# A change to a kernel

A Trainium2 kernel in Tile. Each change is traced through the code before it is run; then its result is given, and at the end why.

## The inputs

From the reference program:

~~~python
D_MODEL = 2048
BATCH = 1
SEQ = 256
DEPTH = 1
CHUNK = 64
Q_BLOCK = 128
FOX_HEADS = 8
FOX_HEAD_DIM = 128
FOX_WIDTH = FOX_HEADS * FOX_HEAD_DIM
CONV_WIDTH = 1024
CONV_K = 3
N_BRANCHES = 2
PLE_DIM = 256
N_GROUPS = 4
EXPERTS_PER_GROUP = 8
N_EXPERTS = N_GROUPS * EXPERTS_PER_GROUP
TOP_K_IN_GROUP = 2
EXPERT_FF = 512
NORM_EPS = 1e-6
IN_COLS = 3 * FOX_WIDTH + FOX_HEADS + 3 * CONV_WIDTH + N_BRANCHES * D_MODEL
kernel_name = "hybrid_fox_shortconv_hiermoe_block"
_drawn_inputs = setup_inputs
def setup_inputs(seed: int = 0) -> dict:
    key = jax.random.key(seed)
    ks = jax.random.split(key, 20)
    f32 = jnp.float32
    D, L = D_MODEL, DEPTH
    nrm = lambda k, shape, fan_in: jax.random.normal(k, shape, f32) * (fan_in ** -0.5)
    gain = lambda k, shape: 1.0 + 0.01 * jax.random.normal(k, shape, f32)
    return {
        "x": jax.random.normal(ks[0], (BATCH, SEQ, D), f32),
        "p": jax.random.normal(ks[1], (DEPTH, BATCH, SEQ, PLE_DIM), f32),
        "g_mix": gain(ks[2], (L, D)),
        "w_in": nrm(ks[3], (L, D, IN_COLS), D),
        "b_f": jax.random.uniform(ks[4], (L, FOX_HEADS), f32, 1.0, 4.0),
        "conv_w": nrm(ks[5], (L, CONV_K, CONV_WIDTH), CONV_K),
        "w_branch_a": nrm(ks[6], (L, FOX_WIDTH, D), FOX_WIDTH),
        "w_branch_b": nrm(ks[7], (L, CONV_WIDTH, D), CONV_WIDTH),
        "w_out": nrm(ks[8], (L, D, D), D),
        "g_ffn": gain(ks[9], (L, D)),
        "w_router_group": nrm(ks[10], (L, D, N_GROUPS), D),
        "b_router_group": 0.01 * jax.random.normal(ks[11], (L, N_GROUPS), f32),
        "w_router_expert": nrm(ks[12], (L, D, N_EXPERTS), D),
        "b_router_expert": 0.01 * jax.random.normal(ks[13], (L, N_EXPERTS), f32),
        "w_gate_up": nrm(ks[14], (L, N_EXPERTS, D, 2 * EXPERT_FF), D),
        "w_down": nrm(ks[15], (L, N_EXPERTS, EXPERT_FF, D), EXPERT_FF),
        "g_ple": gain(ks[16], (L, D)),
        "w_ple_gate": nrm(ks[17], (L, D, D), D),
        "w_ple_proj": nrm(ks[18], (L, PLE_DIM, D), PLE_DIM),
        "g_final": gain(ks[19], (D,)),
    }
def setup_inputs(seed=0):
    import zlib
    import numpy as np
    out = dict(_drawn_inputs(seed))
    spreads = {}
    factors = {'g_mix': 3.024,
     'g_ffn': 4.388,
     'b_router_group': 6.888,
     'b_router_expert': 8.0,
     'g_ple': 8.0,
     'g_final': 5.838}
    for name, (base, spread) in spreads.items():
        noise = np.random.default_rng([zlib.crc32(name.encode()), seed]).standard_normal(out[name].shape)
        drawn = base * np.exp(spread * noise) if base else spread * noise
        out[name] = __import__('jax').numpy.asarray(drawn.astype(out[name].dtype))
    for name, factor in factors.items():
        out[name] = (out[name] * factor).astype(out[name].dtype)
    return out
~~~

## The kernel

This version passes the check below.

~~~python
from contextlib import ExitStack
import concourse.bass as bass
import concourse.tile as tile
from concourse import mybir
from concourse._compat import with_exitstack
F32 = mybir.dt.float32
FR = mybir.dt.float32r
BF = mybir.dt.bfloat16
I32 = mybir.dt.int32
U32 = mybir.dt.uint32
AF = mybir.ActivationFunctionType
OP = mybir.AluOpType
AX = mybir.AxisListType
P = 128
T = 256
NT = 2
D = 2048
KD = D // P
H = 8
FW = 1024
CW = 1024
NG = 4
EPG = 8
NE = 32
FF = 512
PD = 256
CAP = 32
EPS = 1e-6
BIG = 1024.0
NEG = -1.0e30
LOOK = 3
@with_exitstack
def block_kernel(
    ctx: ExitStack,
    tc: tile.TileContext,
    x, p, g_mix, w_in, b_f, conv_w, w_branch_a, w_branch_b, w_out, g_ffn,
    w_router_group, b_router_group, w_router_expert, b_router_expert,
    w_gate_up, w_down, g_ple, w_ple_gate, w_ple_proj, g_final, out,
):
    nc = tc.nc
    V, S, G, PE, SY = nc.vector, nc.scalar, nc.gpsimd, nc.tensor, nc.sync
    const = ctx.enter_context(tc.tile_pool(name="const", bufs=1))
    small = ctx.enter_context(tc.tile_pool(name="small", bufs=2))
    blocks = ctx.enter_context(tc.tile_pool(name="blocks", bufs=1))
    ev = ctx.enter_context(tc.tile_pool(name="ev", bufs=2))
    dram = ctx.enter_context(tc.tile_pool(name="dram", bufs=1, space=bass.MemoryType.DRAM))
    psum = ctx.enter_context(tc.tile_pool(name="psum", bufs=4, space=bass.MemoryType.PSUM))
    ctx.enter_context(tc.manual_schedule())
    uid = [0]
    def nm(s):
        uid[0] += 1
        return f"{s}_{uid[0]}"
    def acc():
        return psum.tile([P, 512], F32, name=nm("acc"), tag="acc")
    def tmp():
        return psum.tile([P, 512], F32, name=nm("tmp"), tag="tmp")
    def blk(b, shape, dt=F32):
        return blocks.tile(shape, dt, name=nm(f"b{b}"), tag=f"b{b}")
    xs = [blk(21 + t, [P, D]) for t in range(NT)]
    xr = x.rearrange("o (t p) d -> p (o t) d", p=P)
    def load_x(c):
        for t in range(NT):
            SY.dma_start(out=xs[t][:, c * 512:(c + 1) * 512], in_=xr[:, t, c * 512:(c + 1) * 512])
    gp = ev.tile([72, P], F32, name="gp", tag="pt")
    SY.dma_start(out=gp[0:16, :], in_=g_mix.rearrange("o (c p) -> (o c) p", p=P))
    S.dma_start(out=gp[16:32, :], in_=g_ffn.rearrange("o (c p) -> (o c) p", p=P))
    S.dma_start(out=gp[32:48, :], in_=g_ple.rearrange("o (c p) -> (o c) p", p=P))
    S.dma_start(out=gp[48:72, :], in_=conv_w.rearrange("o j (c p) -> (o j c) p", p=P))
    load_x(0)
    jp = ev.tile([P, P], I32, name="jp", tag="lg")
    G.iota(jp, pattern=[[1, P]], base=0, channel_multiplier=-1)
    ident = const.tile([P, P], F32, name="ident")
    V.tensor_scalar(ident, jp, 0.0, None, op0=OP.is_equal)
    bfb = const.tile([P, H], F32, name="bfb")
    rb = const.tile([P, NG + NE], F32, name="rb")
    wr = small.tile([P, KD, NG + NE], F32, name="wr", tag="wr", bufs=1)
    gps = tmp()
    PE.transpose(gps[:, 0:72], gp, ident[0:72, 0:72])
    gc = const.tile([P, 72], F32, name="gc")
    V.tensor_copy(gc, gps[:, 0:72])
    ntri = const.tile([P, T], F32, name="ntri")
    V.tensor_scalar(ntri[:, 0:P], jp, 0.0, -1.0, op0=OP.is_ge, op1=OP.mult)
    V.memset(ntri[:, P:T], -1.0)
    mask = const.tile([P, P], F32, name="mask")
    V.tensor_scalar(mask, jp, 0.0, NEG, op0=OP.is_gt, op1=OP.mult)
    strib = const.tile([P, P], BF, name="strib")
    V.tensor_scalar(strib, jp, 0.0, None, op0=OP.is_gt)
    onesb = const.tile([P, P], BF, name="onesb")
    V.memset(onesb, 1.0)
    iof = const.tile([P, NE], F32, name="iof")
    G.iota(iof, pattern=[[1, NE]], base=0, channel_multiplier=0, allow_small_or_imprecise_dtypes=True)
    iob = const.tile([P, CAP], F32, name="iob")
    V.tensor_scalar(iob, iof[:, 0:CAP], -BIG, None, op0=OP.add)
    LG = const.tile([P, NT, 8], F32, name="LG")
    V.memset(LG, NEG)
    def rms(dst, parts):
        n = parts.shape[-1]
        ms = small.tile([P, NT], F32, name=nm("ms"), tag="ms")
        V.reduce_sum(ms, parts, axis=AX.X)
        V.tensor_scalar(ms, ms, 1.0 / D, EPS, op0=OP.mult, op1=OP.add)
        sq = small.tile([P, NT], F32, name=nm("sq"), tag="sq")
        S.activation(sq, ms, AF.Sqrt)
        V.reciprocal(dst, sq)
        t1 = small.tile([P, NT], F32, name=nm("t1"), tag="t1")
        V.tensor_mul(t1, dst, dst)
        V.tensor_mul(t1, t1, ms)
        V.tensor_scalar(t1, t1, -0.5, 1.5, op0=OP.mult, op1=OP.add)
        V.tensor_mul(dst, dst, t1)
    def split(h, l, src, scale=None):
        if scale is None:
            S.activation(h, src, AF.Copy)
            V.tensor_sub(l, src, h.bitcast(F32))
        else:
            S.activation(h, src, AF.Copy, scale=scale)
            V.scalar_tensor_tensor(l, src, scale, h.bitcast(F32), op0=OP.mult, op1=OP.subtract)
    fillers = []
    def pump(n=1):
        while n > 0 and fillers:
            try:
                next(fillers[0])
                n -= 1
            except StopIteration:
                fillers.pop(0)
    def drain():
        while fillers:
            pump()
    def rotate(lst):
        lst.append(lst.pop(0))
        return lst[-1]
    Y4 = 23
    EARLY = [23, 1, 2, 3, 8, 9, 10, 11, 12, 13, 20]
    free = EARLY + [18, 19, 14, 15, 16, 17, 5, 6, 7, 0]
    def rot_blk(shape):
        return blk(rotate(free), shape)
    def retire(*bs):
        for b in bs:
            free.remove(b)
    class Experts:
        def __init__(self, alloc):
            self.alloc = alloc
            self.q = []
            self.n = 0
        def load_to(self, n):
            while self.n < min(n, 12 * NE):
                e, c = divmod(self.n, 12)
                if c < 8:
                    wt = self.alloc([P, 2, 2 * FF])
                    SY.dma_start(out=wt, in_=w_gate_up[0, e, 2 * c * P:(2 * c + 2) * P, :].rearrange(
                        "(k p) n -> p k n", p=P))
                else:
                    wt = self.alloc([P, D])
                    SY.dma_start(out=wt, in_=w_down[0, e, (c - 8) * P:(c - 7) * P, :])
                self.q.append(wt)
                self.n += 1
        def get(self, n):
            self.load_to(n + 1)
            return self.q.pop(0)
    ex1 = Experts(rot_blk)
    class Gemm:
        def __init__(self, spool, load):
            self.sp = spool
            self.load = load
            self.halves = []
            self.ns = 0
            self.nl = 0
            self.i = 0
            self.cur = {}
            self.look = LOOK
        def add(self, src, col, n, ks, acts, evac, before=None):
            cell = {}
            for k in range(0, ks, 2):
                self.halves.append((src, col, n, ks, k, acts, evac, before, cell))
        def load_to(self, j):
            while self.nl < min(j, len(self.halves)):
                src, col, n, ks, k, acts, evac, before, cell = self.halves[self.nl]
                kt = 4 if n > 256 else 8
                if k % kt == 0:
                    w = self.load([P, kt, n])
                    SY.dma_start(out=w, in_=src[0, k * P:(k + kt) * P, col:col + n].rearrange(
                        "(k p) n -> p k n", p=P))
                    cell[k] = w
                self.nl += 1
        def split_to(self, j):
            self.load_to(j)
            while self.ns < min(j, len(self.halves)):
                src, col, n, ks, k, acts, evac, before, cell = self.halves[self.ns]
                kt = 4 if n > 256 else 8
                w = cell[k - k % kt]
                sb = self.sp([P, 2, 2, n])
                split(sb[:, 0], sb[:, 1], w[:, k % kt:k % kt + 2, :])
                self.cur[self.ns] = sb
                self.ns += 1
        def run(self, upto=None, per=1):
            end = len(self.halves) if upto is None else upto
            while self.i < end:
                i = self.i
                src, col, n, ks, k, acts, evac, before, cell = self.halves[i]
                self.split_to(i + 1)
                if k == 0:
                    if before:
                        before()
                    cell["ps"] = [acc() for _ in range(NT)]
                self.split_to(i + 1 + self.look)
                sb = self.cur.pop(i)
                for kk in range(2):
                    for t in range(NT):
                        ah, al = acts(k + kk, t)
                        o = cell["ps"][t][:, 0:n]
                        PE.matmul(o, ah, sb[:, 0, kk, :], start=(k + kk == 0), stop=False)
                        PE.matmul(o, ah, sb[:, 1, kk, :], start=False, stop=False)
                        PE.matmul(o, al, sb[:, 0, kk, :], start=False, stop=(k + kk == ks - 1))
                if k + 2 == ks:
                    evac(cell["ps"])
                self.i += 1
                if src is w_out and 20 in RING and self.nl >= len(self.halves) - 34:
                    RING.remove(20)
                if src is w_out and self.i % 3 == 0:
                    ex1.load_to(min(ex1.n + 1, len(EARLY)))
                pump(per)
    def pairs(h, l):
        return lambda k, t: (h[:, k, t * P:(t + 1) * P], l[:, k, t * P:(t + 1) * P])
    HT_H, HT_L = (0, 1), (2, 3)
    MG = ((4, 5), (6, 7))
    RING = [18, 19, 20]
    SPLIT = [14, 15, 16, 17]
    def ring(shape):
        return blk(rotate(RING), shape)
    def sblk(shape):
        return blk(rotate(SPLIT), shape, FR)
    r1 = const.tile([P, NT], F32, name="r1")
    rq = const.tile([P, NT], F32, name="rq")
    r2 = const.tile([P, NT], F32, name="r2")
    ss1 = const.tile([P, NT, 4], F32, name="ss1")
    ss2 = const.tile([P, NT, 5], F32, name="ss2")
    rps = None
    if True:
        hTh = [blk(b, [P, 8, T], FR) for b in HT_H]
        hTl = [blk(b, [P, 8, T], FR) for b in HT_L]
        def hact(k, t):
            sl = slice(t * P, (t + 1) * P)
            return hTh[k // 8][:, k % 8, sl], hTl[k // 8][:, k % 8, sl]
        g = Gemm(sblk, ring)
        def make_h(c4):
            for c in range(4 * c4, 4 * c4 + 4, 2):
                pv = tmp().rearrange("p (c t) -> p c t", c=2)
                for cc in range(2):
                    for t in range(NT):
                        PE.transpose(pv[:, cc, t * P:(t + 1) * P], xs[t][:, (c + cc) * P:(c + cc + 1) * P], ident)
                for cc in range(2):
                    split(hTh[c // 8][:, c % 8 + cc, :], hTl[c // 8][:, c % 8 + cc, :], pv[:, cc, :], gc[:, c + cc:c + cc + 1])
        qT = blk(4, [P, H, T])
        kT = blk(5, [P, H, T])
        vs = blk(6, [P, NT, FW])
        fs = small.tile([P, NT, H], F32, name="fs", tag="fs", bufs=1)
        ath = blk(8, [P, H, T], FR)
        atl = blk(9, [P, H, T], FR)
        bmh = blk(10, [P, H, T], FR)
        bml = blk(11, [P, H, T], FR)
        def norm1():
            for t in range(NT):
                for c in range(4):
                    jk = ev.tile([P, 512], F32, name=nm("jk"), tag="lg")
                    S.activation(jk, xs[t][:, c * 512:(c + 1) * 512], AF.Square, accum_out=ss1[:, t, c:c + 1])
                    if c % 2:
                        yield
            rms(r1, ss1)
            V.tensor_scalar(rq, r1, float(P) ** -0.5, None, op0=OP.mult)
            yield
        def late_loads():
            for _ in range(6):
                yield
            SY.dma_start(out=bfb, in_=b_f.broadcast_to([P, H]))
            SY.dma_start(out=rb[:, 0:NG], in_=b_router_group.broadcast_to([P, NG]))
            SY.dma_start(out=rb[:, NG:], in_=b_router_expert.broadcast_to([P, NE]))
            SY.dma_start(out=wr[:, :, 0:NG], in_=w_router_group.rearrange("o (k p) c -> p (o k) c", p=P))
            SY.dma_start(out=wr[:, :, NG:], in_=w_router_expert.rearrange("o (k p) c -> p (o k) c", p=P))
            yield
        fillers.append(norm1())
        fillers.append(late_loads())
        def scaled(dst, ps, r, n=512):
            S.activation(dst[:, 0, :], ps[0][:, 0:n], AF.Copy, scale=r[:, 0:1])
            V.tensor_scalar(dst[:, 1, :], ps[1][:, 0:n], r[:, 1:2], None, op0=OP.mult)
        def qk_evac(dst, j, r):
            def f(ps):
                sbt = blk(12, [P, NT, 512])
                scaled(sbt, ps, r)
                def gen():
                    yield
                    for t in range(NT):
                        pt = tmp().rearrange("p (h t) -> p h t", h=4)
                        for h in range(4):
                            PE.transpose(pt[:, h, :], sbt[:, t, h * P:(h + 1) * P], ident)
                        V.tensor_copy(dst[:, 4 * j:4 * j + 4, t * P:(t + 1) * P], pt)
                        yield
                fillers.append(gen())
            return f
        for j in range(2):
            g.add(w_in, j * 512, 512, KD, hact, qk_evac(qT, j, rq))
        for j in range(2):
            g.add(w_in, FW + j * 512, 512, KD, hact, qk_evac(kT, j, r1))
        def attention():
            z = fs
            ab = small.tile([P, NT, H], F32, name="ab", tag="ab", bufs=1)
            V.tensor_scalar(ab, z, -1.0, None, op0=OP.mult)
            V.tensor_tensor(ab, ab, z, op=OP.max)
            yield
            S.activation(ab, ab, AF.Exp, scale=-1.0)
            yield
            yield
            S.activation(ab, ab, AF.Ln, bias=1.0)
            lf = small.tile([P, NT, H], F32, name="lf", tag="lf", bufs=1)
            V.scalar_tensor_tensor(lf, z, 0.0, ab, op0=OP.min, op1=OP.subtract)
            yield
            yield
            cp = tmp()
            PE.matmul(cp[:, 0:H], ntri[:, 0:P], lf[:, 0, :], start=True, stop=True)
            PE.matmul(cp[:, H:2 * H], ntri[:, P:T], lf[:, 0, :], start=True, stop=False)
            PE.matmul(cp[:, H:2 * H], ntri[:, 0:P], lf[:, 1, :], start=False, stop=True)
            cs = small.tile([P, NT, H], F32, name="cs", tag="cs", bufs=1)
            V.tensor_scalar(cs, cp[:, 0:2 * H].rearrange("p (t h) -> p t h", t=NT), -1.0, None, op0=OP.mult)
            yield
            ncB = blk(7, [P, H, T])
            crow = dram.tile([H, T], F32, name="crow")
            ct = tmp()
            PE.matmul(ct[0:H, 0:T], lf[:, 0, :], ntri, start=True, stop=False)
            PE.matmul(ct[0:H, P:T], lf[:, 1, :], ntri[:, 0:P], start=False, stop=True)
            cts = ev.tile([H, T], F32, name="cts", tag="pt")
            V.tensor_copy(cts, ct[0:H, 0:T])
            G.dma_start(out=crow, in_=cts)
            G.dma_start(out=ncB, in_=crow.rearrange("h t -> (h t)").rearrange("(o n) -> o n", o=1).broadcast_to(
                [P, H * T]).rearrange("p (h t) -> p h t", h=H))
            for _ in range(4):
                yield
            for h4 in range(0, H, 4):
                V.tensor_add(ncB[:, h4:h4 + 4, P:T], ncB[:, h4:h4 + 4, P:T],
                             mask[:, None, :].to_broadcast([P, 4, P]))
                yield
            def logits(h):
                pl = tmp()
                PE.matmul(pl[:, 0:P], qT[:, h, 0:P], kT[:, h, 0:P], start=True, stop=True)
                PE.matmul(pl[:, P:P + T], qT[:, h, P:T], kT[:, h, :], start=True, stop=True)
                lg = ev.tile([P, 384], F32, name=nm("lg"), tag="lg")
                V.scalar_tensor_tensor(lg[:, 0:P], pl[:, 0:P], cs[:, 0, h:h + 1], ncB[:, h, 0:P],
                                       op0=OP.add, op1=OP.add)
                V.tensor_add(lg[:, 0:P], lg[:, 0:P], mask)
                V.scalar_tensor_tensor(lg[:, P:384], pl[:, P:384], cs[:, 1, h:h + 1], ncB[:, h, :],
                                       op0=OP.add, op1=OP.add)
                m = small.tile([P, 4], F32, name=nm("m"), tag="m")
                V.reduce_max(m[:, 0:1], lg[:, 0:P], axis=AX.X, negate=True)
                V.reduce_max(m[:, 1:2], lg[:, P:384], axis=AX.X, negate=True)
                S.activation(lg[:, 0:P], lg[:, 0:P], AF.Exp, bias=m[:, 0:1], accum_out=m[:, 2:3])
                S.activation(lg[:, P:384], lg[:, P:384], AF.Exp, bias=m[:, 1:2], accum_out=m[:, 3:4])
                V.reciprocal(m[:, 2:4], m[:, 2:4])
                V.tensor_scalar(lg[:, 0:P], lg[:, 0:P], m[:, 2:3], None, op0=OP.mult)
                V.tensor_scalar(lg[:, P:384], lg[:, P:384], m[:, 3:4], None, op0=OP.mult)
                return lg
            def ptrans(lg):
                pt = tmp()
                for i in range(3):
                    PE.transpose(pt[:, i * P:(i + 1) * P], lg[:, i * P:(i + 1) * P], ident)
                ptb = ev.tile([P, 384], F32, name=nm("pt"), tag="pt")
                S.activation(ptb, pt[:, 0:384], AF.Copy)
                return ptb
            def pv(h, ptb):
                po = tmp()
                PE.matmul(po[:, 0:T], vs[:, 0, h * P:(h + 1) * P], ptb[:, 0:T], start=True, stop=False)
                PE.matmul(po[:, P:T], vs[:, 1, h * P:(h + 1) * P], ptb[:, T:384], start=False, stop=True)
                split(ath[:, h, :], atl[:, h, :], po[:, 0:T])
            lgs, pts = {}, {}
            for s in range(H + 2):
                if s < H:
                    lgs[s] = logits(s)
                    yield
                if 0 <= s - 1 < H:
                    pts[s - 1] = ptrans(lgs.pop(s - 1))
                    yield
                if s >= 2:
                    pv(s - 2, pts.pop(s - 2))
                    yield
        def v_evac(j):
            def f(ps):
                n = 344 if j < 2 else 336
                for t in range(NT):
                    o = vs[:, t, j * 344:j * 344 + n]
                    if t == 0:
                        S.activation(o, ps[t][:, 0:n], AF.Copy, scale=r1[:, t:t + 1])
                    else:
                        V.tensor_scalar(o, ps[t][:, 0:n], r1[:, t:t + 1], None, op0=OP.mult)
                    if j == 2:
                        V.scalar_tensor_tensor(fs[:, t, :], ps[t][:, n:344], r1[:, t:t + 1], bfb,
                                               op0=OP.mult, op1=OP.add)
                if j == 2:
                    fillers.append(attention())
            return f
        for j in range(3):
            g.add(w_in, 2 * FW + j * 344, 344, KD, hact, v_evac(j))
        U0 = 3 * FW + H
        B0 = U0 + CW
        C0 = B0 + CW
        GA = C0 + CW
        GB = GA + D
        conv = {}
        def u_evac(j):
            def f(ps):
                ub = blk(12, [P, 2, NT, 512])
                scaled(ub[:, 0], ps, r1)
                conv["u"] = ub
            return f
        def cg_evac(j):
            def f(ps):
                us = conv["u"][:, 0]
                for t in range(NT):
                    V.scalar_tensor_tensor(us[:, t, :], ps[t], r1[:, t:t + 1], us[:, t, :],
                                           op0=OP.mult, op1=OP.mult)
                zy = blk(13, [P, 2, 4, T])
                zT, yT = zy[:, 0], zy[:, 1]
                conv["y"] = yT
                def gen():
                    yield
                    for t in range(NT):
                        pt = tmp().rearrange("p (h t) -> p h t", h=4)
                        for h in range(4):
                            PE.transpose(pt[:, h, :], us[:, t, h * P:(h + 1) * P], ident)
                        S.activation(zT[:, :, t * P:(t + 1) * P], pt, AF.Copy)
                        yield
                    for c in range(4):
                        w = [gc[:, 48 + 8 * k + 4 * j + c:49 + 8 * k + 4 * j + c] for k in range(3)]
                        V.tensor_scalar(yT[:, c, :], zT[:, c, :], w[2], None, op0=OP.mult)
                        V.scalar_tensor_tensor(yT[:, c, 1:T], zT[:, c, 0:T - 1], w[1], yT[:, c, 1:T],
                                               op0=OP.mult, op1=OP.add)
                        V.scalar_tensor_tensor(yT[:, c, 2:T], zT[:, c, 0:T - 2], w[0], yT[:, c, 2:T],
                                               op0=OP.mult, op1=OP.add)
                        if c % 2:
                            yield
                fillers.insert(0, gen())
            return f
        def bg_evac(j):
            def f(ps):
                sbt = conv["u"][:, 1]
                scaled(sbt, ps, r1)
                yT = conv["y"]
                def gen():
                    yield
                    for t in range(NT):
                        pt = tmp().rearrange("p (h t) -> p h t", h=4)
                        for h in range(4):
                            PE.transpose(pt[:, h, :], sbt[:, t, h * P:(h + 1) * P], ident)
                        sl = slice(t * P, (t + 1) * P)
                        V.tensor_mul(yT[:, :, sl], pt, yT[:, :, sl])
                        split(bmh[:, 4 * j:4 * j + 4, sl], bml[:, 4 * j:4 * j + 4, sl], yT[:, :, sl])
                        yield
                fillers.insert(0, gen())
            return f
        for j in range(2):
            g.add(w_in, U0 + j * 512, 512, KD, hact, u_evac(j))
            g.add(w_in, C0 + j * 512, 512, KD, hact, cg_evac(j))
            g.add(w_in, B0 + j * 512, 512, KD, hact, bg_evac(j))
        merged = {}
        sig = {}
        def gate_evac(which):
            def f(ps):
                if which == "a":
                    sig["t"] = blk(12, [P, 2, NT, 512])
                sg = sig["t"][:, "ab".index(which)]
                for t in range(NT):
                    S.activation(sg[:, t, :], ps[t], AF.Sigmoid, scale=r1[:, t:t + 1])
                sig[which] = sg
            return f
        def a_evac(ps):
            sg = sig["a"]
            for t in range(NT):
                V.tensor_mul(sg[:, t, :], ps[t], sg[:, t, :])
        def b_evac(n):
            def f(ps):
                sa, sb_ = sig["a"], sig["b"]
                for t in range(NT):
                    V.tensor_mul(sb_[:, t, :], ps[t], sb_[:, t, :])
                    V.tensor_add(sa[:, t, :], sa[:, t, :], sb_[:, t, :])
                def gen():
                    yield
                    for t in range(NT):
                        pt = tmp().rearrange("p (h t) -> p h t", h=4)
                        for h in range(4):
                            PE.transpose(pt[:, h, :], sa[:, t, h * P:(h + 1) * P], ident)
                        mh, ml = merged[n // 2]
                        c0 = 4 * (n % 2)
                        split(mh[:, c0:c0 + 4, t * P:(t + 1) * P], ml[:, c0:c0 + 4, t * P:(t + 1) * P], pt)
                        yield
                fillers.insert(0, gen())
            return f
        def alloc_merged():
            drain()
            for i, bb in enumerate(MG):
                merged[i] = tuple(blk(b, [P, H, T], FR) for b in bb)
        aact = pairs(ath, atl)
        bact = pairs(bmh, bml)
        for n in range(4):
            g.add(w_in, GA + n * 512, 512, KD, hact, gate_evac("a"))
            g.add(w_in, GB + n * 512, 512, KD, hact, gate_evac("b"))
            g.add(w_branch_a, n * 512, 512, H, aact, a_evac, alloc_merged if n == 0 else None)
            g.add(w_branch_b, n * 512, 512, H, bact, b_evac(n))
        def mact(k, t):
            mh, ml = merged[k // 8]
            return mh[:, k % 8, t * P:(t + 1) * P], ml[:, k % 8, t * P:(t + 1) * P]
        x1g = {}
        def o_evac(n, col, w):
            def f(ps):
                if n == 4:
                    dum = small.tile([P, 1], F32, name=nm("dum"), tag="dum", bufs=1)
                    S.activation(dum, ss1[:, 0, 0:1], AF.Sqrt)
                sl = slice(col, col + w)
                for t in range(NT):
                    V.tensor_add(xs[t][:, sl], ps[t][:, 0:w], xs[t][:, sl])
                for t in range(NT):
                    jk = ev.tile([P, 512], F32, name=nm("jk"), tag="lg")
                    S.activation(jk[:, 0:w], xs[t][:, sl], AF.Square, accum_out=ss2[:, t, n:n + 1])
                def gen():
                    nonlocal rps
                    if n == 0:
                        rps = tmp()
                        x1g["t"] = blk(0, [P, 2, 4, T])
                    nch, c0 = w // P, col // P
                    xg_ = x1g["t"][:, n % 2, 0:nch]
                    if n < 3:
                        yield
                    for t in range(NT):
                        pt = tmp().rearrange("p (h t) -> p h t", h=4)[:, 0:nch]
                        for h in range(nch):
                            PE.transpose(pt[:, h, :], xs[t][:, (c0 + h) * P:(c0 + h + 1) * P], ident)
                        V.tensor_mul(xg_[:, :, t * P:(t + 1) * P], pt,
                                     gc[:, 16 + c0:16 + c0 + nch].unsqueeze(2).to_broadcast([P, nch, P]))
                        yield
                    for h in range(nch):
                        k = c0 + h
                        PE.matmul(rps[0:NG + NE, 0:T], wr[:, k, :], xg_[:, h, :], start=(k == 0), stop=(k == KD - 1))
                        if h % 2:
                            yield
                fillers.append(gen())
            return f
        for n in range(4):
            if n < 3:
                g.add(w_out, n * 512, 512, KD, mact, o_evac(n, n * 512, 512))
            else:
                for h in range(2):
                    g.add(w_out, n * 512 + h * 256, 256, KD, mact, o_evac(n + h, n * 512 + h * 256, 256))
        g.look = 0
        for c in range(4):
            g.load_to(2 * c + 1)
            if c < 3:
                load_x(c + 1)
            make_h(c)
            if c:
                g.run(2 * c, 0)
            g.split_to(2 * c + 2)
        g.look = LOOK
        pump(3)
        g.run(7, 0)
        pump(3)
        g.run()
        drain()
        rms(r2, ss2)
        lT = ev.tile([NG + NE, T], F32, name="lT", tag="pt")
        V.tensor_copy(lT, rps[0:NG + NE, 0:T])
        pr = tmp()
        for t in range(NT):
            PE.transpose(pr[:, t * 36:(t + 1) * 36], lT[:, t * P:(t + 1) * P], ident[0:36, 0:36])
        LE = small.tile([P, NT, NE], F32, name="LE", tag="LE", bufs=1)
        for t in range(NT):
            V.scalar_tensor_tensor(LG[:, t, 0:NG], pr[:, t * 36:t * 36 + NG], r2[:, t:t + 1], rb[:, 0:NG],
                                   op0=OP.mult, op1=OP.add)
            V.scalar_tensor_tensor(LE[:, t, :], pr[:, t * 36 + NG:(t + 1) * 36], r2[:, t:t + 1], rb[:, NG:],
                                   op0=OP.mult, op1=OP.add)
    gm8 = small.tile([P, NT, 8], F32, name="gm8", tag="gm8", bufs=1)
    gi8 = small.tile([P, NT, 8], U32, name="gi8", tag="gi8", bufs=1)
    for t in range(NT):
        V.max(gm8[:, t, :], LG[:, t, :])
        V.max_index(gi8[:, t, :], gm8[:, t, :], LG[:, t, :])
    gif = small.tile([P, NT, 1], F32, name="gif", tag="gif", bufs=1)
    V.tensor_copy(gif, gi8[:, :, 0:1])
    pen = small.tile([P, NT, NG], F32, name="pen", tag="pen", bufs=1)
    V.tensor_tensor(pen, iof[:, None, 0:NG].to_broadcast([P, NT, NG]), gif.to_broadcast([P, NT, NG]),
                    op=OP.not_equal)
    for t in range(NT):
        lv = LE[:, t, :].rearrange("p (g e) -> p g e", g=NG)
        V.scalar_tensor_tensor(lv, pen[:, t, :].unsqueeze(2).to_broadcast([P, NG, EPG]), NEG, lv,
                               op0=OP.mult, op1=OP.add)
    v8 = small.tile([P, NT, 8], F32, name="v8", tag="v8", bufs=1)
    i8 = small.tile([P, NT, 8], U32, name="i8", tag="i8", bufs=1)
    for t in range(NT):
        V.max(v8[:, t, :], LE[:, t, :])
        V.max_index(i8[:, t, :], v8[:, t, :], LE[:, t, :])
    i2 = small.tile([P, NT, 2], F32, name="i2", tag="i2", bufs=1)
    V.tensor_copy(i2, i8[:, :, 0:2])
    M1 = small.tile([P, NT, NE], F32, name="M1", tag="M1", bufs=1)
    M2 = small.tile([P, NT, NE], F32, name="M2", tag="M2", bufs=1)
    Mb = small.tile([P, NT, NE], BF, name="Mb", tag="Mb", bufs=1)
    for k, M in ((0, M1), (1, M2)):
        V.tensor_tensor(M, iof[:, None, :].to_broadcast([P, NT, NE]),
                        i2[:, :, k:k + 1].to_broadcast([P, NT, NE]), op=OP.is_equal)
    V.tensor_add(Mb, M1, M2)
    pp_ = tmp()
    PE.matmul(pp_[:, 0:NE], strib, Mb[:, 0, :], start=True, stop=True)
    PE.matmul(pp_[:, NE:2 * NE], onesb, Mb[:, 0, :], start=True, stop=False)
    PE.matmul(pp_[:, NE:2 * NE], strib, Mb[:, 1, :], start=False, stop=True)
    pos = const.tile([P, NT, NE], F32, name="pos")
    V.scalar_tensor_tensor(pos, Mb, -BIG, pp_[:, 0:2 * NE].rearrange("p (t e) -> p t e", t=NT),
                           op0=OP.mult, op1=OP.add)
    nri = const.tile([P, 1], I32, name="nri")
    def counts():
        cn = tmp()
        for t in range(NT):
            PE.matmul(cn[:, 0:NE], onesb, Mb[:, t, :], start=(t == 0), stop=(t == 1))
        mx = small.tile([P, 1], F32, name="mx", tag="mx", bufs=1)
        V.reduce_max(mx, cn[:, 0:NE], axis=AX.X)
        ge = small.tile([P, 8], F32, name="ge", tag="ge", bufs=1)
        V.tensor_scalar(ge, iof[:, 0:8], float(CAP), mx[:, 0:1], op0=OP.mult, op1=OP.is_lt)
        nrf = small.tile([P, 1], F32, name="nrf", tag="nrf", bufs=1)
        V.reduce_sum(nrf, ge, axis=AX.X)
        V.tensor_copy(nri, nrf)
    iob4 = iob[:, None, :].to_broadcast([P, 4, CAP])
    Wt = const.tile([P, NT, NE], F32, name="Wt")
    def weights():
        gm = small.tile([P, NT], F32, name="gm", tag="gm", bufs=1)
        V.tensor_scalar(gm, gm8[:, :, 0], -1.0, None, op0=OP.mult)
        vm = small.tile([P, NT], F32, name="vm", tag="vm", bufs=1)
        V.tensor_scalar(vm, v8[:, :, 0], -1.0, None, op0=OP.mult)
        sm = small.tile([P, NT, 2], F32, name="sm", tag="sm", bufs=1)
        eg = small.tile([P, NT, 8], F32, name="eg", tag="eg", bufs=1)
        ee = small.tile([P, NT, NE], F32, name="ee", tag="ee", bufs=1)
        pk = small.tile([P, NT, 2], F32, name="pk", tag="pk", bufs=1)
        for t in range(NT):
            S.activation(eg[:, t, :], LG[:, t, :], AF.Exp, bias=gm[:, t:t + 1], accum_out=sm[:, t, 0:1])
            S.activation(ee[:, t, :], LE[:, t, :], AF.Exp, bias=vm[:, t:t + 1], accum_out=sm[:, t, 1:2])
            S.activation(pk[:, t, :], v8[:, t, 0:2], AF.Exp, bias=vm[:, t:t + 1])
        V.reciprocal(sm, sm)
        V.tensor_tensor(pk, pk, sm[:, :, 1:2].to_broadcast([P, NT, 2]), op=OP.mult)
        den = small.tile([P, NT, 1], F32, name="den", tag="den", bufs=1)
        V.reduce_sum(den, pk, axis=AX.X)
        V.reciprocal(den, den)
        V.tensor_tensor(pk, pk, sm[:, :, 0:1].to_broadcast([P, NT, 2]), op=OP.mult)
        V.tensor_tensor(pk, pk, den.to_broadcast([P, NT, 2]), op=OP.mult)
        for t in range(NT):
            V.tensor_scalar(Wt[:, t, :], M1[:, t, :], pk[:, t, 0:1], None, op0=OP.mult)
            V.scalar_tensor_tensor(Wt[:, t, :], M2[:, t, :], pk[:, t, 1:2], Wt[:, t, :], op0=OP.mult, op1=OP.add)
    x2 = [None, None]
    def quad_sel(q):
        SS = ev.tile([P, 2, NT, 4, CAP], F32, name=nm("SS"), tag="lg")
        for t in range(NT):
            for e in range(4):
                V.tensor_scalar(SS[:, 1, t, e, :], iob, pos[:, t, 4 * q + e:4 * q + e + 1], r2[:, t:t + 1],
                                op0=OP.is_equal, op1=OP.mult)
        return SS
    def gather(xg, Sr, c4):
        ps = tmp().rearrange("p (c s) -> p c s", c=4)
        for c in range(4):
            k = 4 * c4 + c
            for t in range(NT):
                PE.matmul(ps[:, c, :], xs[t][:, k * P:(k + 1) * P], Sr[:, t].rearrange("p e s -> p (e s)"),
                          start=(t == 0), stop=(t == 1))
        V.tensor_mul(xg[:, 4 * c4:4 * c4 + 4, :], ps,
                     gc[:, 16 + 4 * c4:20 + 4 * c4].unsqueeze(2).to_broadcast([P, 4, P]))
    def quad_wsel(Sq, SwT, q):
        ps = tmp()
        for t in range(NT):
            V.tensor_tensor(Sq[:, t], pos[:, t, 4 * q:4 * q + 4].unsqueeze(2).to_broadcast([P, 4, CAP]), iob4,
                            op=OP.is_equal)
            V.tensor_tensor(Sq[:, t], Sq[:, t], Wt[:, t, 4 * q:4 * q + 4].unsqueeze(2).to_broadcast([P, 4, CAP]),
                            op=OP.mult)
            PE.transpose(ps[:, t * P:(t + 1) * P], Sq[:, t].rearrange("p e s -> p (e s)"), ident)
        V.tensor_copy(SwT, ps[:, 0:T])
        return SwT
    def gate_up(e, i, xg, c, gu, ex):
        wt = ex.get(12 * e + c)
        for kk in range(2):
            k = 2 * c + kk
            wv = wt[:, kk, :].rearrange("p (a b) -> p a b", a=2)
            for j in range(4):
                PE.matmul(gu[32 * j:32 * j + 32, 0:2 * P], xg[:, k, CAP * i:CAP * i + CAP],
                          wv[:, :, P * j:P * j + P], start=(k == 0), stop=(k == KD - 1), tile_position=(0, 32 * j))
    def hidden(gu):
        hh = ev.tile([P, 2, P], F32, name=nm("hh"), tag="pt")
        sg, hT = hh[:, 0], hh[:, 1]
        S.activation(sg, gu[:, 0:P], AF.Sigmoid)
        V.tensor_mul(sg, gu[:, 0:P], sg)
        V.tensor_mul(sg, gu[:, P:2 * P], sg)
        ph = tmp()
        PE.transpose(ph[:, 0:P], sg, ident)
        S.activation(hT, ph[:, 0:P], AF.Copy)
        return hT
    def down(e, i, hT, y4, ex):
        py = [acc(), acc()]
        for f in range(4):
            wt = ex.get(12 * e + 8 + f)
            for c in range(4):
                PE.matmul(py[c % 2][32 * c:32 * c + 32, :], hT[:, 32 * f:32 * f + 32], wt[:, 512 * c:512 * c + 512],
                          start=(f == 0), stop=(f == 3), tile_position=(0, 32 * c))
        for c in range(4):
            o = y4[CAP * i:CAP * i + CAP, 512 * c:512 * c + 512]
            if c % 2 == 0:
                S.activation(o, py[0][32 * c:32 * c + 32, :], AF.Copy)
            else:
                V.tensor_copy(o, py[1][32 * c:32 * c + 32, :])
    def combine(SwT, y4, base, extra=None):
        for c in range(4):
            sl = slice(512 * c, 512 * c + 512)
            for t in range(NT):
                ps = acc()
                PE.matmul(ps, SwT[:, t * P:(t + 1) * P], y4[:, sl], start=True, stop=True)
                V.tensor_add(x2[t][:, sl], ps, base[t][:, sl])
            if extra:
                extra(c)
    ss3 = const.tile([P, NT, 4], F32, name="ss3")
    ss4 = const.tile([P, NT, 5], F32, name="ss4")
    r3 = const.tile([P, NT], F32, name="r3")
    r4 = const.tile([P, NT], F32, name="r4")
    ppl = []
    tail = {}
    def ple_load():
        retire(12, 13)
        psb = blk(13, [P, NT, PD])
        SY.dma_start(out=psb, in_=p.rearrange("l o (t p) c -> p (l o t) c", p=P))
        tail["psb"] = psb
    def ple_proj():
        pTt = small.tile([P, 2, T], F32, name="pTt", tag="wr", bufs=1)
        for t in range(NT):
            pt = tmp()
            for c in range(2):
                PE.transpose(pt[:, c * P:(c + 1) * P], tail["psb"][:, t, c * P:(c + 1) * P], ident)
            V.tensor_copy(pTt[:, :, t * P:(t + 1) * P], pt[:, 0:2 * P].rearrange("p (c t) -> p c t", c=2))
        ws = []
        for c in range(2):
            wt = rot_blk([P, D])
            SY.dma_start(out=wt, in_=w_ple_proj[0, c * P:(c + 1) * P, :])
            ws.append(wt)
        for t in range(NT):
            ppl.append(blk(12 + t, [P, D]))
            for n in range(4):
                ps = acc()
                for c in range(2):
                    PE.matmul(ps, pTt[:, c, t * P:(t + 1) * P], ws[c][:, 512 * n:512 * n + 512],
                              start=(c == 0), stop=(c == 1))
                S.activation(ppl[t][:, 512 * n:512 * n + 512], ps, AF.Copy)
    def y4_tile(ex, initial):
        if initial:
            ex.load_to(12)
            retire(Y4)
        return blk(Y4, [P, D])
    def experts(ex, first, extra=None):
        for q in range(8):
            SS = quad_sel(q)
            Sq, Sr = SS[:, 0], SS[:, 1]
            xg = blk(4, [P, KD, P])
            y4 = None
            SwT = None
            for i in range(4):
                e = 4 * q + i
                if first and e == 1:
                    ex.load_to(len(free) + 1)
                    retire(0, 1)
                if first and e == 27:
                    ple_load()
                if first and e == 30:
                    retire(14, 15, 16, 17, 5, 6, 18, 19, 20)
                gu = acc()
                for c in range(8):
                    if i == 0 and c % 2 == 0:
                        gather(xg, Sr, c // 2)
                    gate_up(e, i, xg, c, gu, ex)
                hT = hidden(gu)
                if first and q == 7 and i == 1:
                    ple_proj()
                if y4 is None:
                    y4 = y4_tile(ex, first and q == 0)
                down(e, i, hT, y4, ex)
                if i == 0:
                    if first and q == 0:
                        counts()
                        weights()
                    SwT = quad_wsel(Sq, SS[:, 1].rearrange("p t e s -> p (t e s)"), q)
            if first and q == 0:
                x2[:] = [blk(t, [P, D]) for t in range(NT)]
                combine(SwT, y4, xs)
            else:
                combine(SwT, y4, x2, extra if first and q == 7 else None)
    xT = {}
    def xact(k, t):
        xh, xl = xT[k // 8]
        return xh[:, k % 8, t * P:(t + 1) * P], xl[:, k % 8, t * P:(t + 1) * P]
    PG = [2, 3, 8, 9, 10, 11, 7]
    g2 = Gemm(sblk, lambda sh: blk(rotate(PG), sh))
    def p_evac(n, col, w):
        def f(ps):
            if n == 0:
                drain()
            sl = slice(col, col + w)
            sgs = []
            for t in range(NT):
                sg = ev.tile([P, 512], F32, name=nm("sgp"), tag="lg")[:, 0:w]
                S.activation(sg, ps[t][:, 0:w], AF.Sigmoid, scale=r3[:, t:t + 1])
                sgs.append(sg)
            if n == 4:
                dum = small.tile([P, 1], F32, name=nm("dum"), tag="dum", bufs=1)
                S.activation(dum, ss3[:, 0, 0:1], AF.Sqrt)
            for t in range(NT):
                V.tensor_mul(sgs[t], sgs[t], ppl[t][:, sl])
                V.tensor_add(x2[t][:, sl], x2[t][:, sl], sgs[t])
                S.activation(sgs[t], x2[t][:, sl], AF.Square, accum_out=ss4[:, t, n:n + 1])
            for t in range(NT):
                V.tensor_mul(x2[t][:, sl], x2[t][:, sl], tail["gfb"][:, sl])
        return f
    for n in range(4):
        if n < 3:
            g2.add(w_ple_gate, n * 512, 512, KD, xact, p_evac(n, n * 512, 512))
        else:
            for h in range(2):
                g2.add(w_ple_gate, n * 512 + h * 256, 256, KD, xact, p_evac(n + h, n * 512 + h * 256, 256))
    def before_loop(c):
        if c == 0:
            g2.load_to(6)
        if c < 3:
            g2.split_to(c + 1)
    experts(ex1, True, before_loop)
    tail["gfb"] = blk(6, [P, D])
    S.dma_start(out=tail["gfb"], in_=g_final.rearrange("(o d) -> o d", o=1).broadcast_to([P, D]))
    nr = nc.values_load(nri[0:1, 0:1], min_val=1, max_val=8)
    with tc.For_i(1, nr, 1):
        V.tensor_scalar(pos, pos, -float(CAP), None, op0=OP.add)
        experts(Experts(ring), False)
    PG += RING
    for i in range(2):
        xT[i] = (blk((4, Y4)[i], [P, 8, T], FR), blk(21 + i, [P, 8, T], FR))
    def ple_in(c4):
        for c in range(4 * c4, 4 * c4 + 4, 2):
            pv = tmp().rearrange("p (c t) -> p c t", c=2)
            for cc in range(2):
                for t in range(NT):
                    PE.transpose(pv[:, cc, t * P:(t + 1) * P], x2[t][:, (c + cc) * P:(c + cc + 1) * P], ident)
            for cc in range(2):
                xh, xl = xT[(c + cc) // 8]
                split(xh[:, (c + cc) % 8, :], xl[:, (c + cc) % 8, :], pv[:, cc, :], gc[:, 32 + c + cc:33 + c + cc])
    def norm3():
        for c4 in range(4):
            for t in range(NT):
                sl = slice(c4 * 512, (c4 + 1) * 512)
                jk = ev.tile([P, 512], F32, name=nm("jk"), tag="lg")
                S.activation(jk, x2[t][:, sl], AF.Square, accum_out=ss3[:, t, c4:c4 + 1])
                yield
        rms(r3, ss3)
        yield
    fillers.append(norm3())
    for c4 in range(4):
        ple_in(c4)
        if c4:
            g2.run(2 * c4, 2 if c4 < 3 else 1)
    g2.run()
    rms(r4, ss4)
    orr = out.rearrange("o (t p) d -> p (o t) d", p=P)
    for h in range(4):
        for t in range(NT):
            sl = slice(h * 512, (h + 1) * 512)
            if t == 0:
                S.activation(x2[t][:, sl], x2[t][:, sl], AF.Copy, scale=r4[:, t:t + 1])
            else:
                V.tensor_scalar(x2[t][:, sl], x2[t][:, sl], r4[:, t:t + 1], None, op0=OP.mult)
            SY.dma_start(out=orr[:, t, sl], in_=x2[t][:, sl])
_INS = ["x", "p", "g_mix", "w_in", "b_f", "conv_w", "w_branch_a", "w_branch_b", "w_out", "g_ffn",
        "w_router_group", "b_router_group", "w_router_expert", "b_router_expert",
        "w_gate_up", "w_down", "g_ple", "w_ple_gate", "w_ple_proj", "g_final"]
def kernel(**inputs):
    import numpy as _np
    import concourse.bacc as _bacc
    import concourse.tile as _tile
    from concourse import mybir as _mybir
    from concourse.bass_utils import run_bass_kernel_spmd as _run
    nc = _bacc.Bacc("TRN2", target_bir_lowering=False, num_devices=1)
    arrays, args = {}, []
    for name in _INS:
        a = _np.ascontiguousarray(inputs[name])
        arrays[f"in_{name}_dram"] = a
        args.append(nc.dram_tensor(f"in_{name}_dram", a.shape, _mybir.dt.from_np(a.dtype), kind="ExternalInput").ap())
    args.append(nc.dram_tensor("out_0_dram", (1, T, D), _mybir.dt.float32, kind="ExternalOutput").ap())
    with _tile.TileContext(nc) as tc:
        block_kernel(tc, *args)
    r = _run(nc, [arrays], core_ids=[0])
    return r.results[0]["out_0_dram"]
~~~

## The check

Each version is built for the chip and then run in the instruction-level simulator with its race detector on. The run must end, and the outputs must be finite and agree with the reference within bounds. A version can fail by a data race, a semaphore race, a deadlock, NaN or inf, wrong values, a read of memory that it has not written, or a refusal by the build. The simulator fills memory that was never written with NaN and refuses most reads of bytes that still belong to an earlier tile. Tile gives a tile its slot at its first write; tiles of one tag take their slots in the order in which the code first writes them, while other ready work may be reordered; a deadlock over slots is found when the kernel is built.

## Change 1, to the kernel above

~~~diff
--- before.py
+++ after.py
@@ -700,15 +700,12 @@
                 S.activation(o, py[0][32 * c:32 * c + 32, :], AF.Copy)
             else:
                 V.tensor_copy(o, py[1][32 * c:32 * c + 32, :])
-    def combine(SwT, y4, base, extra=None):
-        for c in range(4):
-            sl = slice(512 * c, 512 * c + 512)
-            for t in range(NT):
-                ps = acc()
-                PE.matmul(ps, SwT[:, t * P:(t + 1) * P], y4[:, sl], start=True, stop=True)
-                V.tensor_add(x2[t][:, sl], ps, base[t][:, sl])
-            if extra:
-                extra(c)
+    def combine(SwT, y4, base, c):
+        sl = slice(512 * c, 512 * c + 512)
+        for t in range(NT):
+            ps = acc()
+            PE.matmul(ps, SwT[:, t * P:(t + 1) * P], y4[:, sl], start=True, stop=True)
+            V.tensor_add(x2[t][:, sl], ps, base[t][:, sl])
     ss3 = const.tile([P, NT, 4], F32, name="ss3")
     ss4 = const.tile([P, NT, 5], F32, name="ss4")
     r3 = const.tile([P, NT], F32, name="r3")
@@ -740,12 +737,12 @@
                     PE.matmul(ps, pTt[:, c, t * P:(t + 1) * P], ws[c][:, 512 * n:512 * n + 512],
                               start=(c == 0), stop=(c == 1))
                 S.activation(ppl[t][:, 512 * n:512 * n + 512], ps, AF.Copy)
-    def y4_tile(ex, initial):
+    def y4_tile(ex, yb, initial):
         if initial:
             ex.load_to(12)
             retire(Y4)
-        return blk(Y4, [P, D])
-    def experts(ex, first, extra=None):
+        return blk(yb, [P, D])
+    def experts(ex, first, yb):
         for q in range(8):
             SS = quad_sel(q)
             Sq, Sr = SS[:, 0], SS[:, 1]
@@ -770,7 +767,7 @@
                 if first and q == 7 and i == 1:
                     ple_proj()
                 if y4 is None:
-                    y4 = y4_tile(ex, first and q == 0)
+                    y4 = y4_tile(ex, yb, first and q == 0)
                 down(e, i, hT, y4, ex)
                 if i == 0:
                     if first and q == 0:
@@ -779,9 +776,10 @@
                     SwT = quad_wsel(Sq, SS[:, 1].rearrange("p t e s -> p (t e s)"), q)
             if first and q == 0:
                 x2[:] = [blk(t, [P, D]) for t in range(NT)]
-                combine(SwT, y4, xs)
-            else:
-                combine(SwT, y4, x2, extra if first and q == 7 else None)
+            if first and q == 7:
+                return SwT, y4
+            for c in range(4):
+                combine(SwT, y4, xs if first and q == 0 else x2, c)
     xT = {}
     def xact(k, t):
         xh, xl = xT[k // 8]
@@ -814,21 +812,17 @@
         else:
             for h in range(2):
                 g2.add(w_ple_gate, n * 512 + h * 256, 256, KD, xact, p_evac(n + h, n * 512 + h * 256, 256))
-    def before_loop(c):
-        if c == 0:
-            g2.load_to(6)
-        if c < 3:
-            g2.split_to(c + 1)
-    experts(ex1, True, before_loop)
+    SwT7, y7 = experts(ex1, True, Y4)
+    g2.load_to(2)
     tail["gfb"] = blk(6, [P, D])
     S.dma_start(out=tail["gfb"], in_=g_final.rearrange("(o d) -> o d", o=1).broadcast_to([P, D]))
     nr = nc.values_load(nri[0:1, 0:1], min_val=1, max_val=8)
     with tc.For_i(1, nr, 1):
         V.tensor_scalar(pos, pos, -float(CAP), None, op0=OP.add)
-        experts(Experts(ring), False)
+        experts(Experts(ring), False, 14)
     PG += RING
     for i in range(2):
-        xT[i] = (blk((4, Y4)[i], [P, 8, T], FR), blk(21 + i, [P, 8, T], FR))
+        xT[i] = (blk((4, 5)[i], [P, 8, T], FR), blk(21 + i, [P, 8, T], FR))
     def ple_in(c4):
         for c in range(4 * c4, 4 * c4 + 4, 2):
             pv = tmp().rearrange("p (c t) -> p c t", c=2)
@@ -848,10 +842,14 @@
         rms(r3, ss3)
         yield
     fillers.append(norm3())
+    combine(SwT7, y7, x2, 0)
     for c4 in range(4):
+        if c4 < 3:
+            combine(SwT7, y7, x2, c4 + 1)
+        g2.split_to(2 * c4 + 2)
         ple_in(c4)
         if c4:
-            g2.run(2 * c4, 2 if c4 < 3 else 1)
+            g2.run(2 * c4, 2)
     g2.run()
     rms(r4, ss4)
     orr = out.rearrange("o (t p) d -> p (o t) d", p=P)
~~~

### Trace

1. The diff, in order.
   - `combine` now takes one column chunk `c` and loses its `extra` callback. It touches tag `acc`, `x2`, `SwT` and `y4`.
   - `y4_tile` and `experts` take a block number `yb`: 23 in the first pass, 14 in the loop.
   - The first pass returns `SwT, y4` at q=7 without combining. Other quads loop over c themselves.
   - `before_loop` goes. `g2.load_to(2)` alone comes before the loop.
   - `xT[0][0]` stays in b4, and `xT[1][0]` moves from b23 to b5.
   - After the loop, `combine(SwT7, y7, x2, c)` is interleaved with `g2.split_to`, `ple_in` and `g2.run(2 * c4, 2)`.

2. Names. `extra` no longer occurs, and both `experts` calls pass three arguments. `x2[:]` is filled at q=0, before the first `combine` reads `x2[t]`. For q=0 the base is `xs`, afterwards `x2`, as before. `SwT7` and `y7` are bound before use, because q=7 returns.

3. The sum. The overflow loop adds its quads to `x2` while the q=7 part of the first pass is still missing. `x2` is a plain sum, so the order alters only rounding. The loop rewrites `pos`, but `SwT7` was made by `quad_wsel` before that, and it holds `Sq` times `Wt`, transposed. The loop does not write `xs` or y7. All contributions arrive, provided each chunk is combined before it is consumed.

4. Is y7 overwritten in the loop? It is in b23. The loop writes `blk(4)` for `xg`, `blk(14)` for y4, and ring blocks. The rest of the tail uses b0, b1, b5, b4, b21, b22, `PG`, `SPLIT`, b6, b12 and b13. None is 23, since `Y4` has left the `xT` tuple. With bufs=1, a second b23 writer would have blocked. There is none.

5. Does b14 hold something across the loop? It belongs to `SPLIT`, and formerly three splits were held over the loop. Now `g2.load_to(2)` makes no split: half 0 loads `[P,4,512]` into b2 (the first of `PG`), half 1 shares it, and no `sblk` is called. The ex1 weights that used b14 were queued before `retire(14, ...)` at e=30, and all are popped by e=31. So b14 is free for eight y4 tiles per trip, each read last by its own quad's `combine`. The size is 2048*4 = 8192 bytes, the same as a split tile of 2*2*512*4.

6. b5 for `xT[1]`: retired from `free` at e=30, its last weight tile consumed by e=31, unused in the loop. `[P,8,T]` is 8192 bytes, no growth. b21 and b22 are `xs`, last read by `gather` in the loop. The first writes of their `xT` halves come in `ple_in`, afterwards. The late combine has base `x2`, so it does not read `xs`.

7. The harder place: `SwT7` is `SS[:, 1]` of q=7, tag `lg`, bufs=2, and now stays live through the loop. Each trip calls `quad_sel` eight times on that tag. Would the second call need the slot of `SwT7`, whose last reader is after the loop? With strict alternation it would never be freed. The passing code settles the allocation policy: `rps = tmp()` is first written during the w_out stage and read only after `drain()`, while eight other `tmp()` tiles pass through the same four-slot tag. Slots therefore come from whichever tile is released. One `lg` slot is left for the loop.

8. Is one slot enough? In the loop, SS(q) is read last by the matmuls of `combine(..., 3)` for quad q, and SS(q+1) is first written by `quad_sel(q+1)`, which is later in the code. At no time do two SS tiles need to coexist. At q=0 of a trip, the SS of the previous trip has likewise been read. It runs serially but does not stop.

9. Uses of `lg` after the loop and before the last combine. At c4=1, `g2.run(2, 2)` pumps twice for each of two halves, so four `jk` tiles are written by the Square activation. Nothing reads them, so each frees the remaining slot. `combine(..., 3)` is at c4=2 ahead of `g2.run(4, 2)`. `p_evac` needs two `lg` tiles together, first at half 7, in the final `g2.run()`. By then `SwT7` is released.

10. Do chunks get read too early? Combines: 0 and 1 before `ple_in(0)`, 2 before `ple_in(1)`, 3 before `ple_in(2)`. `ple_in(c4)` reads chunk c4, already complete. `norm3` at c4=1 squares chunks 0 and 1 for both t; at c4=2 its four pumps square chunks 2 and 3, after combine 3. At c4=3 it reaches `rms(r3, ss3)`. `p_evac` n=0 also drains before reading `r3` and before it changes `x2`.

11. The split ring, four tiles. c4=0: `split_to(2)` takes two. c4=1: `split_to(4)` takes the other two, loading half 2 into b3. `run(2)`: i=0 asks for `split_to(4)`, nothing new; i=1 asks for `split_to(5)`, which reuses the tile of half 0, already multiplied. c4=2: `split_to(6)` reuses half 1's. `run(4)` goes to 7, reusing half 2's. c4=3: `split_to(8)` reuses half 3's, and `run(6)` at i=5 goes to 9 after half 4 is consumed. No request precedes its release. Activations: `run(2 * c4)` reads k up to 4*c4-1, made by the previous `ple_in`.

12. PSUM. The g2 cell opened at i=0 holds two `acc` banks through c4=2, where `combine` 3 needs at most two more of four. At c4=1 `combine` comes before the cell. `ple_in` and its transposes use `tmp`. Accumulating groups sit in separate banks, so a `start` there cannot clear g2's bits, which the Trainium skill's PSUM page ties to one bank and the written quadrants.

13. Loads. The DMA to b2 before the loop waits on ex1's or `ple_proj`'s last reader through the tile release. The loop weights use `RING`, which lost 20 and is 18 and 19; these join `PG` only after the loop. b2 is not written in the loop. `gfb` in b6 is as before.

14. Weighing. No unordered access, early read or missing slot was found. The riskiest new access is the read of `SwT7` after the loop, from a two-slot tag that the loop cycles through. It closes on the serial life of SS tiles and on the `rps` evidence about slot choice. What remains is how the builder treats a held slot of a tag also used inside a loop, for which no line shows a fault. The forecast is that the version passes.

Verdict before the run: it passes the check (chance of passing: 86 in 100).

### Result

The version deadlocked.

~~~text
DeadlockException: Deadlock detected!
Tile SS_1261_9331 (needed by I-9318, BassTileLoopBlock from kernel.py::820) is waiting for a slot of tag 'lg' of pool 'ev' (bufs=2); only 1 of that tag's slots is held (by SS_1169_8722), but this control-flow block can't start until as many are free as its body uses.
If the tiles on a line above must be live at the same time, raise bufs= for their tag or give some of them another tag.
  line 880, in kernel: with _tile.TileContext(nc) as tc:
~~~

## Trying a fix

The message says that the loop block needs SS_1261 on tag `lg` of pool `ev` (bufs=2), while SS_1169 holds one slot. The block cannot start until as many slots are free as its body uses. The loop's `quad_sel` calls use the two-slot tag. `SwT7` is `SS[:, 1]` of q=7, so SS_1169 is that tile. The new line `return SwT, y4` carries it past the loop to `combine(SwT7, y7, x2, c4 + 1)`, and the loop waits for a reader that stands behind it. Serial use inside the body does not help. The selection must survive outside `lg`. Tag `wr` of `small` is free after `ple_proj` and unused by the loop, and fits 1024 bytes without growing. A copy there releases SS before the loop; raising bufs for `lg` would cost space.

~~~diff
--- before.py
+++ after.py
@@ -778,5 +778,7 @@
                 x2[:] = [blk(t, [P, D]) for t in range(NT)]
             if first and q == 7:
-                return SwT, y4
+                sw7 = small.tile([P, T], F32, name="sw7", tag="wr", bufs=1)
+                V.tensor_copy(sw7, SwT)
+                return sw7, y4
             for c in range(4):
                 combine(SwT, y4, xs if first and q == 0 else x2, c)
~~~

The copy becomes the last reader of the q=7 selection, so both `lg` slots are free at loop entry. `sw7` is first written after `pTt` was read by the projection matmuls, and nothing later takes `wr`. It needs 1024 bytes of a slot sized for 2304. y7 stays in b23, which the loop never allocates; b4, b14, b18 and b19 are free at entry. A hidden fault in the interleaved tail remains the main risk, though its counts of `acc`, split and `lg` tiles close. Chance of passing: 88 in 100.

The patched version passed the check.

The run confirms that the build orders the loop block and that the check's values hold with the copied selection; nothing was run on a chip. The patch cures the fault: `sw7` carries the q=7 selection past the loop, so its `SS` tile ends before it. The late combines stay. It adds one `V.tensor_copy` and holds the `wr` slot through the loop. `y7` needs no such mend, since the loop never allocates b23.

## Why change 1 failed

The rule that decides the case comes from the message: a control-flow block "can't start until as many are free as its body uses". A tile that is written before the block and read after it, and that the body does not use, must therefore sit outside the slots that the block claims at its start.

In the original kernel, `combine` for q=7 ran inside `experts(ex1, True, before_loop)`, ahead of the loop. Its matmuls were the last readers of the `SS` tile, so both `lg` slots could be free when the block began.

On a chip. The build stops while the instructions are being ordered, so no program exists and nothing reaches a chip.

The trace in hindsight. Step 8 went wrong. It asked "Is one slot enough?" and answered "It runs serially but does not stop", because two `SS` tiles never need to coexist. That counts simultaneous need inside the body and assumes a loop takes slots one by one like straight code. The block claims them together at its start.

Step 7 holds for the choice of slots, but its evidence does not reach a loop: `rps` lives only across straight code, with no control-flow block inside its life. Its finding, one slot left, was correct and was the failing count.

The change also moves the loop's y4 to b14, which keeps b23 out of the body while `y7` is held. Step 4 applied that test to b23, but `lg` did not get the same test. Step 14 named the right access and closed it on these two steps. The patched version puts the held selection in `wr`, a tag that the body does not use.

To carry over. When a change keeps a tile that the body does not use live across a `For_i` or another control-flow block, compare the slots of its tag left free at the block's start with those the whole body uses, not with how many body tiles are live at once.
